# A change to a kernel

A Trainium2 kernel in raw Bass. Each change is traced through the code before it is run; then its result is given, and at the end why.

## The inputs

From the reference program:

~~~python
D_MODEL = 1024
BATCH = 1
SEQ = 256
DEPTH = 1
D_MIX = 512
N_BRANCH = 3
GLA_HEADS = 4
GLA_DK = 64
GLA_DV = 128
GLA_RANK = 16
GLA_TAU = 16.0
GLA_CHUNK = 64
POOL_WINDOWS = (2, 4, 8, 16)
POOL_GROUPS = 4
POOL_GC = D_MIX // POOL_GROUPS
MOBA_HEADS = 8
MOBA_DH = D_MIX // MOBA_HEADS
MOBA_BLOCK = 256
MOBA_TOPK = 3
MOBA_QBLOCK = 128
D_FF = -(-8 * D_MODEL // (3 * 256)) * 256
EPS = 1e-6
NEG = -1e30
IN_SIZES = (GLA_HEADS * GLA_DK, GLA_HEADS * GLA_DK, GLA_HEADS * GLA_DV, GLA_RANK,
            GLA_HEADS * GLA_DV, D_MIX, D_MIX, D_MIX, D_MIX, N_BRANCH * D_MODEL)
D_IN = sum(IN_SIZES)
CHUNK = 64
NEG_BIG = -1e30
HG_HEADS = 8
HG_DK = 128
HG_DV = 128
HG_QK = HG_HEADS * HG_DK
HG_W = HG_HEADS * HG_DV
ML_HEADS = 4
ML_DQK = 128
ML_DV = 256
ML_CONV = 4
ML_QK = ML_HEADS * ML_DQK
ML_W = ML_HEADS * ML_DV
MB_HEADS = 16
MB_P = 64
MB_GROUPS = 4
MB_N = 128
MB_CONV = 4
MB_W = MB_HEADS * MB_P
MB_CONV_DIM = MB_W + 2 * MB_GROUPS * MB_N
D_FF_2 = 2816
FFN_CONV = 3
def setup_inputs(seed=0):
    out = dict(first_inputs(seed))
    for name, value in second_inputs(seed + 1).items():
        if name != "x":
            out[name + "_2"] = value
    return out
def setup_inputs(seed=0):
    import zlib
    import numpy as np
    out = dict(_drawn_inputs(seed))
    spreads = {}
    factors = {'hg_norm_g_2': 7.161,
     'ml_conv_b_2': 8.0,
     'ml_norm_g_2': 7.109,
     'mb_conv_b_2': 6.664,
     'mb_d_2': 4.949,
     'mb_norm_g_2': 3.735,
     'ffn_conv_b_2': 6.475,
     'norm2_g_2': 5.228}
    for name, (base, spread) in spreads.items():
        noise = np.random.default_rng([zlib.crc32(name.encode()), seed]).standard_normal(out[name].shape)
        drawn = base * np.exp(spread * noise) if base else spread * noise
        out[name] = jnp.asarray(drawn.astype(out[name].dtype))
    for name, factor in factors.items():
        out[name] = (out[name] * factor).astype(out[name].dtype)
    return out
~~~

## The kernel

This version passes the check below. Parts that the changes do not touch are left out, as marked.

~~~python
import concourse.bass as bass
from concourse import mybir
from contextlib import ExitStack
import numpy as np
F32 = mybir.dt.float32
F32R = mybir.dt.float32r
I32 = mybir.dt.int32
ACT = mybir.ActivationFunctionType
ALU = mybir.AluOpType
AX = mybir.AxisListType
T = 256
D = 1024
# ... lines 13 to 21 left out
MQ, MK, MV = 12, 16, 20
# ... lines 23 to 33 left out
PAIRS1 = (
# ... lines 35 to 37 left out
    + [("B", "copy", MQ + 2 * j, 0.125) for j in range(2)]
    + [("B", "copy", MK + 2 * j, 1.0) for j in range(2)]
    + [("A", "copyA", MV + j, 2) for j in range(2)]
# ... lines 41 to 117 left out
def program(nc, ctx, stream, xt, cols, consts, masks, g1w, g2w, poolw, rows_w, rows, gains, out):
# ... lines 119 to 121 left out
    def S(name):
        if name not in sems:
            sems[name] = ctx.enter_context(nc.semaphore(name))
        return sems[name]
# ... lines 126 to 129 left out
    HF = sb("HF", [128, KT, T])
# ... lines 131 to 135 left out
    P = sb("P", [128, POOL_TILES, T])
# ... lines 137 to 141 left out
    SC = sb("SC", [128, 128])
# ... lines 143 to 163 left out
    def _(sp):
# ... lines 165 to 175 left out
        for name, dst, src in (("G1W", G1W, g1w), ("G2W", G2W, g2w), ("PLW", PLW, poolw), ("RW", RW, rows)):
# ... lines 177 to 189 left out
    def bank(n):
        return pm[:, n * 512:(n + 1) * 512]
# ... lines 192 to 274 left out
        form, kind, at, arg = spec
# ... lines 276 to 293 left out
        form, kind, at, arg = spec
# ... lines 295 to 430 left out
    def stat(n, i):
        at = 88 + 10 * (n % 3) + i
        return SC[:, at:at + 1]
# ... lines 434 to 459 left out
    def post_dve(dve, n, use):
        gain = words(POST_GAIN[n], 0, D)
# ... lines 462 to 511 left out
    def load_sqrt(act):
        link(act, act.activation(SC[:, 123:124], SC[:, 125:126], ACT.Sqrt))
# ... lines 514 to 522 left out
    eps1, eps4, one, eps16 = (SC[:, 127:128], SC[:, 126:127], SC[:, 125:126], SC[:, 124:125])
    def words(tile, start, n):
        return P[:, :, :].rearrange("p a t -> p (a t)")[:, tile * T + start:tile * T + start + n]
    def head_of(m, h):
        return C[:, CHEAD + 15 - h:CHEAD + 15 - h + m]
    def row_sel(rows, h, n=128, at=0):
        return C[at:at + rows, CIDENT + at + h:CIDENT + at + h + 1].to_broadcast([rows, n])
    def gated(r):
        if r == 0:
            return dict(nt=2, hp=2, dk=64, q=P[:, GQ:GQ + 2, :], k=P[:, GK:GK + 2, :], b=HF[:, 0:2, :], d=HF[:, 2:4, :],
                        z=(HF[:, 4:6, :], HF[:, 6:8, :]), s=HF[:, 4:6, :], l=HF[:, 2:4, :], A=34, o=GQ, r=GR, v=lambda v, h: words(GV + 2 * v, h * 128, 128),
                        scale=1.0 / 16, y=0, gain="gla_norm")
        h0 = 4 * (r - 1)
        return dict(nt=4, hp=1, dk=128, q=P[:, HQ + h0:HQ + h0 + 4, :], k=P[:, HK:HK + 4, :] if r == 1 else U[:, 6:10, :], b=P[:, HFG + h0:HFG + h0 + 4, :],
                    d=HF[:, 0:4, :], z=(HF[:, 4:8, :], U[:, 10:14, :]), s=HF[:, 4:8, :] if r == 1 else P[:, LQ:LQ + 4, :],
                    l=HF[:, 0:4, :] if r == 1 else P[:, LK:LK + 4, :], A=None, o=HQ + h0, r=HG + h0,
                    v=lambda v, h: words(HI + 4 * v, (h0 + h) * 128, 128), scale=1.0, y=h0, gain="hg_norm")
# ... lines 540 to 542 left out
        at = score_slot(g, h) * 384
# ... lines 544 to 547 left out
    def gated_a(g):
        return words(g["A"], 0, 1536) if g["A"] is not None else U[:, 0:6, :].rearrange("p a t -> p (a t)")
# ... lines 550 to 560 left out
    def gated_pe(pe, r, st):
# ... lines 562 to 567 left out
        for n in range(9):
# ... lines 569 to 582 left out
            for h in range(4):
                tile, j = divmod(h, g["hp"])
                rows = slice(j * g["dk"], (j + 1) * g["dk"])
                at_h = b0 + score_slot(g, h) * 256
                if n == 1:
                    i = pe.matmul(pm[:, at_h:at_h + 128], z[rows, tile, 0:128],
                                  z[rows, tile, 128:256], start=True, stop=True)
                    continue
                for u in range(2):
                    if n == 2:
                        at = u * 128
                        i = pe.matmul(pm[0:64, at_h + at + 64:at_h + at + 128], z[rows, tile, at:at + 64],
                                      z[rows, tile, at + 64:at + 128], start=True, stop=True)
# ... lines 596 to 598 left out
                    i = pe.matmul(pm[:, at_h + u * 128:at_h + u * 128 + 128], lhs[rows, tile, at],
                                  rhs[rows, tile, at], start=True, stop=True)
# ... lines 601 to 698 left out
            link(dve, dve.tensor_scalar(g["k"], g["k"], -0.25, 0.25, ALU.mult, ALU.add))
        dve.scalar_tensor_tensor(z, logits, -1.0, logits, ALU.mult, ALU.min).then_inc(S("gate_abs"), 1)
    def gated_decay_dve(dve, r, tiles):
        g = gated(r)
        z, l, logits = g["s"], g["l"], gated_logits(g, r)
        if tiles.start == 0:
            dve.wait_ge(S("gate_log"), r + 1)
            link(dve, dve.scalar_tensor_tensor(l, logits, 0.0, z, ALU.min, ALU.subtract))
        for t in range(tiles.start, tiles.stop):
            i = dve.tensor_tensor_scan(g["b"][:, t, :], one.to_broadcast([128, 256]), l[:, t, :], 0.0, ALU.mult, ALU.add)
            if t < g["nt"] - 1:
                link(dve, i)
            else:
                i.then_inc(S("gated_inputs_ready"), 1)
                dve.wait_ge(S("gated_inputs_ready"), r + 1)
    def gated_dve(dve, r, st):
        g = gated(r)
        A = gated_a(g).rearrange("p (h j t) -> p h j t", h=4, j=3)
        def take(n):
            dve.wait_ge(S("scores_ready"), 9 * r + n + 1)
            ps = pm[:, 1024 * (n % 2):1024 * (n % 2) + 1024].rearrange("p (h u t) -> p h u t", h=4, u=2)
            if n == 0:
                i = dve.tensor_tensor(A[:, :, 0::2, :], ps, level_mask(7, F32), ALU.mult)
            else:
                if n == 4:
                    taken_scores(dve, r, 3)
                i = dve.copy_predicated(A[:, :, 0::2, :], level_mask(n - 2, I32), ps)
            i.then_inc(S("scores_masked"), 1)
            taken_scores(dve, r, n)
        def y_low(r):
            g = gated(r)
            o = P[:, g["o"]:g["o"] + 4, :]
            dve.wait_ge(S("gated_y_hi"), r + 1)
            dve.tensor_tensor(Y[:, 8 + g["y"]:12 + g["y"], :], o, Y[:, g["y"]:g["y"] + 4, :].bitcast(F32), ALU.subtract)\
               .then_inc(S("gated_y_done"), 1)
        def differences(n, g=g):
            half = LEVELS[n]
            b, d = blocks(g["b"], half), blocks(g["d"], half)
            dve.tensor_tensor(d, b, b[:, :, half - 1:half].to_broadcast(list(b.shape)), ALU.subtract).then_inc(S("gated_diff_ready"), 1)
        if r < 2:
            differences(0)
        for n in range(8):
            half = LEVELS[n]
            z, q, k = blocks(g["z"][n % 2], half), blocks(g["q"], half), blocks(g["k"], half)
            dve.wait_ge(S("gated_exp"), 2 * (8 * r + n) + 2)
            dve.tensor_tensor(z[:, :, half:], z[:, :, half:], q[:, :, half:], ALU.mult).then_inc(S("gated_z_ready"), 1)
            dve.tensor_tensor(z[:, :, :half], z[:, :, :half], k[:, :, :half], ALU.mult).then_inc(S("gated_z_ready"), 1)
            if n < 7:
                differences(n + 1)
            if r == 2 and n == 0:
                y_low(1)
            if n in MASKED:
                take(n)
            if r == 1 and n == 3:
                wait_evac(dve, BLK2 + 7)
                gated_gates_dve(dve, 2)
            if r == 1 and n in (5, 6):
                gated_decay_dve(dve, 2, (slice(0, 2), slice(2, 4))[n - 5])
            st.go(1 if n + 1 in LEVEL_SLOTS[r] else 0)
        take(8)
        dve.wait_ge(S("gated_r_tanh"), r + 1)
        link(dve, dve.scalar_tensor_tensor(GD(g), GD(g), 1.0, P[:, g["r"]:g["r"] + 4, :], ALU.add, ALU.mult))
        dve.wait_ge(S("gated_o_copied"), r + 1)
        o = P[:, g["o"]:g["o"] + 4, :]
        link(dve, dve.scalar_tensor_tensor(o, o, col(g["gain"]), GD(g), ALU.mult, ALU.mult))
        if r == 1:
            differences(0, gated(2))
        st.go(1)
        dve.wait_ge(S("gated_rms"), r + 1)
        dve.reciprocal(SM[0:4, 256:512], SM[0:4, 0:256]).then_inc(S("gated_rsqrt"), 1)
        st.go(1)
        dve.wait_ge(S("gated_norm_spread"), r + 1)
        dve.tensor_tensor(o, o, pm[:, 1536:2560].rearrange("p (a t) -> p a t", a=4), ALU.mult).then_inc(S("gated_y_ready"), 1)
        if r != 1:
            y_low(r)
    def head_rows(h):
        return slice(64 * (h % 2), 64 * (h % 2) + 64), h // 2
    def probs(h):
        return HF[:, :, :].rearrange("p a t -> p (a t)")[:, (h % 2) * 384:(h % 2) * 384 + 384]
    def turned_probs(h):
# ... lines 779 to 791 stand in the diff
                pe.wait_ge(S("moba_probs"), n)
                if n >= 2:
                    pe.wait_ge(S("moba_turned_copied"), n - 1)
# ... lines 795 to 808 stand in the diff
            i = pe.matmul(pm[:, g * 256:g * 256 + 256], PLW[:, g * 128:g * 128 + 128], P[:, PU + g, :], start=True, stop=True)
        i.then_inc(S("pool_mm"), 1)
    def moba_act(act, st):
        st.go(1)
        for n in range(10):
            if n < 8:
                p = probs(n)
                for u in range(2):
                    at = slice(0, 128) if u == 0 else slice(128, 384)
                    act.wait_ge(S("moba_max"), 2 * n + u + 1)
                    act.activation(p[:, at], p[:, at], ACT.Exp, bias=SC[:, 72 + 2 * n + u:73 + 2 * n + u],
                                   accum_out=SC[:, 88 + 2 * n + u:89 + 2 * n + u]).then_inc(S("moba_exp"), 1)
            st.go(1)
            if 1 <= n < 9:
# ... lines 823 to 831 stand in the diff
        act.wait_ge(S("pool_mm"), 1)
        for g in range(4):
            act.activation(Y[:, 4 + g, :], pm[:, g * 256:g * 256 + 256], ACT.Identity, scale=col("pool_scale", g))\
               .then_inc(S("pool_y_hi"), 1)
    def pool_dve(dve, g):
        u, a = P[:, PU + g, :], P[:, g, :]
        link(dve, dve.tensor_copy(a, u))
        for n in range(g + 1):
            src, dst = (P[:, g, :], P[:, 7, :]) if n % 2 == 0 else (P[:, 7, :], P[:, g, :])
            lag = 1 << n
            link(dve, dve.tensor_tensor(dst[:, lag:], src[:, lag:], src[:, :T - lag], ALU.add))
            link(dve, dve.tensor_copy(dst[:, :lag], src[:, :lag]))
        s = P[:, 7, :] if g % 2 == 0 else P[:, g, :]
        link(dve, dve.tensor_tensor(s[:, 0:16], s[:, 0:16], C[:, CINV + 16 * g:CINV + 16 * g + 16], ALU.mult))
        link(dve, dve.tensor_scalar(s[:, 16:], s[:, 16:], 1.0 / (2 << g), None, ALU.mult))
        dve.tensor_tensor(u, s, u, ALU.subtract).then_inc(S("pool_p"), 1)
        dve.wait_ge(S("pool_p"), g + 1)
    def moba_dve(dve, st):
        st.go(1)
# ... lines 851 to 857 stand in the diff
                for u in range(2):
                    at = slice(0, 128) if u == 0 else slice(128, 384)
                    dve.tensor_reduce(SC[:, 72 + 2 * n + u:73 + 2 * n + u], p[:, at], AX.X, ALU.max, negate=True)\
                       .then_inc(S("moba_max"), 1)
            st.go(1)
            if n < 8:
                den = SC[:, 88 + 2 * n:90 + 2 * n]
                dve.wait_ge(S("moba_exp"), 2 * n + 2)
                link(dve, dve.reciprocal(den, den))
                dve.tensor_scalar(p[:, 0:128], p[:, 0:128], den[:, 0:1], None, ALU.mult)
                dve.tensor_scalar(p[:, 128:384], p[:, 128:384], den[:, 1:2], None, ALU.mult).then_inc(S("moba_probs"), 1)
            if n % 2 and n < 8:
                pool_dve(dve, n // 2)
        for b in range(2):
            dve.wait_ge(S("moba_y_hi"), b + 1)
            dve.tensor_tensor(Y[:, 24 + 2 * b:26 + 2 * b, :], bank(3 + b).rearrange("p (a t) -> p a t", a=2),
                              Y[:, 16 + 2 * b:18 + 2 * b, :].bitcast(F32), ALU.subtract).then_inc(S("y1_ready"), 1)
        for g in range(4):
            dve.wait_ge(S("pool_y_hi"), 2 * (g // 2) + 2)
            dve.scalar_tensor_tensor(Y[:, 12 + g, :], pm[:, g * 256:g * 256 + 256], col("pool_scale", g),
                                     Y[:, 4 + g, :].bitcast(F32), ALU.mult, ALU.subtract).then_inc(S("y1_ready"), 1)
    def rows_pe(pe, st):
        pe.wait_ge(S("rows_w_loaded"), 16)
        for k in range(KT):
            i = pe.matmul(bank(4)[0:68, 0:256], words(ROWS_W, k * 68, 68), HF[:, k, :], start=k == 0, stop=k == KT - 1)
        i.then_inc(S("rows_projected"), 1)
        st.go(2)
        pe.wait_ge(S("rows_ready"), 1)
        for v in range(2):
            at = slice(v * 128, v * 128 + 128)
            pe.matmul(bank(2)[:, v * 4:v * 4 + 4], LR[:, 2, at], C[32:36, CIDENT + 32:CIDENT + 36], start=True, stop=True)
            pe.matmul(bank(3)[:, v * 16:16 + v * 16], DR[:, 1, at], C[0:16, CIDENT:CIDENT + 16], start=True, stop=True)
            i = pe.matmul(bank(3)[:, 32 + v * 16:48 + v * 16], DR[:, 0, at], C[0:16, CIDENT:CIDENT + 16], start=True, stop=True)
        i.then_inc(S("columns_ready"), 1)
    def rows_act(act, st):
        act.wait_ge(S("rows_projected"), 1)
        act.activation(LR[:, 0, :], bank(4)[32:36, 0:256], ACT.Identity, bias=RW[32:36, 0:1]).then_inc(S("rows_biased"), 1)
        act.activation(LR[:, 1, :], bank(4)[64:68, 0:256], ACT.Identity, bias=RW[64:68, 1:2]).then_inc(S("rows_biased"), 1)
        act.activation(DR[:, 0, :], bank(4)[0:16, 0:256], ACT.Identity, bias=RW[0:16, 2:3]).then_inc(S("rows_biased"), 1)
        act.activation(RW[0:16, 4:5], RW[0:16, 3:4], ACT.Exp).then_inc(S("rows_biased"), 1)
        st.go(1)
        act.wait_ge(S("rows_abs"), 2)
        link(act, act.activation(LR[:, 4, :], LR[:, 4, :], ACT.Exp))
        link(act, act.activation(DR[:, 3, :], DR[:, 3, :], ACT.Exp))
        act.activation(LR[:, 4, :], LR[:, 4, :], ACT.Ln, bias=one[32:36]).then_inc(S("rows_log"), 1)
        act.activation(DR[:, 3, :], DR[:, 3, :], ACT.Ln, bias=one[0:16]).then_inc(S("rows_log"), 1)
        st.go(1)
        act.wait_ge(S("columns_ready"), 1)
        act.activation(SC[:, 0:8], bank(2)[:, 0:8], ACT.Copy).then_inc(S("columns_copied"), 1)
        act.activation(SC[:, 8:72], bank(3)[:, 0:64], ACT.Copy).then_inc(S("columns_copied"), 1)
        act.activation(LR[:, 5, :], LR[:, 5, :], ACT.Exp, scale=-1.0).then_inc(S("exp_minus_m"), 1)
        act.wait_ge(S("rows_ready"), 1)
        for (hi, lo), src in SPREADS:
            for to, frm in SPREAD_COLUMNS:
                act.activation(RF[hi, to], src[:, frm], ACT.Copy).then_inc(S("spread_hi"), 1)
    def rows_dve(dve, st):
        dve.wait_ge(S("rows_biased"), 4)
        dve.scalar_tensor_tensor(LR[:, 4, :], LR[:, 1, :], -1.0, LR[:, 1, :], ALU.mult, ALU.min).then_inc(S("rows_abs"), 1)
        dve.scalar_tensor_tensor(DR[:, 3, :], DR[:, 0, :], -1.0, DR[:, 0, :], ALU.mult, ALU.min).then_inc(S("rows_abs"), 1)
        st.go(1)
        dve.wait_ge(S("rows_log"), 2)
        link(dve, dve.scalar_tensor_tensor(LR[:, 4, :], LR[:, 1, :], 0.0, LR[:, 4, :], ALU.min, ALU.subtract))
        link(dve, dve.tensor_tensor_scan(LR[:, 1, :], one[32:36].to_broadcast([4, 256]), LR[:, 4, :], 0.0, ALU.mult, ALU.add))
        link(dve, dve.tensor_tensor(LR[:, 2, :], LR[:, 0, :], LR[:, 1, :], ALU.subtract))
        link(dve, dve.memset(LR[:, 0, :], 0.0))
        link(dve, dve.tensor_tensor_scan(LR[:, 3, :], LR[:, 2, :], LR[:, 0, :], 0.0, ALU.max, ALU.add))
        link(dve, dve.tensor_tensor(LR[:, 5, :], LR[:, 1, :], LR[:, 3, :], ALU.add))
        link(dve, dve.tensor_scalar(LR[:, 3, :], LR[:, 3, :], -1.0, None, ALU.mult))
        link(dve, dve.scalar_tensor_tensor(DR[:, 0, :], DR[:, 0, :], 0.0, DR[:, 3, :], ALU.max, ALU.add))
        link(dve, dve.tensor_scalar(DR[:, 3, :], DR[:, 0, :], RW[0:16, 4:5], -1.0, ALU.mult, ALU.mult))
        dve.tensor_tensor_scan(DR[:, 1, :], one[0:16].to_broadcast([16, 256]), DR[:, 3, :], 0.0, ALU.mult, ALU.add).then_inc(S("rows_ready"), 1)
        dve.wait_ge(S("rows_ready"), 1)
        st.go(1)
        for n, ((hi, lo), src) in enumerate(SPREADS):
            for u, (to, frm) in enumerate(SPREAD_COLUMNS):
                dve.wait_ge(S("spread_hi"), 2 * n + u + 1)
                dve.tensor_tensor(RF[lo, to], src[:, frm], RF[hi, to].bitcast(F32), ALU.subtract).then_inc(S("spread_lo"), 1)
    SPREADS = (((slice(32, 36), slice(96, 100)), LR[:, 3, :]), ((slice(0, 16), slice(64, 80)), DR[:, 1, :]))
    SPREAD_COLUMNS = ((slice(0, 256), slice(0, 256)), (slice(256, 384), slice(128, 256)))
    def spread_row(pe, dst, n, last):
# ... lines 938 to 940 left out
    def mlstm_pe(pe, st):
        for h in range(5):
# ... lines 943 to 957 left out
            if h:
                n = h - 1
                w = words(EW, 768 + (n % 2) * 384, 384)
# ... lines 961 to 965 left out
                for j in range(2):
                    o = bank(3 + n % 2)[:, j * 256:j * 256 + 256]
                    at = n * 256 + j * 128
                    pe.matmul(o, words(LV, at, 128), w[:, 0:256], start=True, stop=False)
                    i = pe.matmul(o[:, 128:256], words(LV + 4, at, 128), w[:, 256:384], start=False, stop=True)
# ... lines 971 to 978 left out
        pe.wait_ge(S("lm_comb"), 1)
        for h in range(4):
            i = pe.matmul(pm[:, h * 256:h * 256 + 256], row_sel(4, h, at=32), LR[:, 2, :], start=True, stop=True)
        i.then_inc(S("lm_spread"), 1)
    def mlstm_act(act, st):
        for b in range(2):
            if b == 0:
                act.wait_ge(S("gated_y_done"), 3)
            act.activation(HF[:, 4 * b:4 * b + 4, :], P[:, LQ + 4 * b:LQ + 4 * b + 4, :], ACT.Tanh, scale=0.5).then_inc(S("lm_tanh"), 1)
        for h in range(4):
            st.go(1)
            e = words(EW, (h % 2) * 384, 384)
            act.wait_ge(S("lm_scores"), h + 1)
            if h >= 2:
                act.wait_ge(S("lm_w"), 2 * (h - 1))
            for v in range(2):
                at = slice(0, 256) if v == 0 else slice(256, 384)
                act.activation(e[:, at], bank(1)[:, at], ACT.Exp, bias=SC[:, v * 4 + h:v * 4 + h + 1]).then_inc(S("lm_exp"), 1)
            st.go(1)
            act.wait_ge(S("lm_h"), h + 1)
            if h == 0:
                act.wait_ge(S("lm_silu"), 2)
            else:
                act.wait_ge(S("lm_sums"), h)
            o = bank(3 + h % 2).rearrange("p (a t) -> p a t", a=2)
            act.activation(HF[:, 2 * h:2 * h + 2, :], o, ACT.Copy).then_inc(S("lm_h_copied"), 1)
            act.activation(P[:, EW + 6:EW + 8, :], o, ACT.Square).then_inc(S("lm_h_copied"), 1)
        load_sqrt(act)
        act.wait_ge(S("lm_ms"), 1)
        act.activation(LR[:, 1, :], LR[:, 1, :], ACT.Sqrt, bias=eps4[32:36], scale=4.0 / 256).then_inc(S("lm_rms"), 1)
        st.go(W_MLSTM[0] + LAST_O + 2 - st.p)
        for b in range(2):
            act.wait_ge(S("lm_y"), b + 1)
            act.activation(Y[:, 16 + 4 * b:20 + 4 * b, :], HF[:, 4 * b:4 * b + 4, :], ACT.Copy).then_inc(S("lm_y_hi"), 1)
            st.go(1)
    def mlstm_dve(dve, st):
        for b in range(2):
            dve.wait_ge(S("lm_tanh"), b + 1)
            x = P[:, LQ + 4 * b:LQ + 4 * b + 4, :]
            dve.scalar_tensor_tensor(x, HF[:, 4 * b:4 * b + 4, :], 1.0, x, ALU.add, ALU.mult).then_inc(S("lm_silu"), 1)
        for h in range(4):
            st.go(1)
            e, w = words(EW, (h % 2) * 384, 384), words(EW, 768 + (h % 2) * 384, 384)
            if h >= 2:
                dve.wait_ge(S("lm_h"), h - 1)
            for v in range(2):
                at = slice(0, 256) if v == 0 else slice(256, 384)
                dve.wait_ge(S("lm_exp"), 2 * h + v + 1)
                dve.scalar_tensor_tensor(w[:, at], bank(0)[:, at], 0.25 * 128 ** -0.5, e[:, at], ALU.mult, ALU.mult).then_inc(S("lm_w"), 1)
            st.go(1)
        dve.wait_ge(S("lm_sums"), 4)
        dve.wait_ge(S("exp_minus_m"), 1)
        a, b, c = (LR[:, n, :] for n in range(3))
        link(dve, dve.tensor_copy(a, bank(2)[32:36, 0:256]))
        link(dve, dve.scalar_tensor_tensor(a, a, -1.0, a, ALU.mult, ALU.max))
        link(dve, dve.tensor_tensor(a, a, LR[:, 5, :], ALU.max))
        link(dve, dve.reciprocal(a, a))
        link(dve, dve.tensor_tensor(b, bank(2)[32:36, 256:512], a, ALU.mult))
        dve.tensor_tensor(b, b, a, ALU.mult).then_inc(S("lm_ms"), 1)
        dve.wait_ge(S("lm_rms"), 1)
        link(dve, dve.reciprocal(c, b))
        dve.tensor_tensor(c, c, a, ALU.mult).then_inc(S("lm_comb"), 1)
        st.go(1)
        dve.wait_ge(S("lm_spread"), 1)
        wait_evac(dve, W_MLSTM[0] + LAST_O, ("act_taken",))
        for h in range(4):
            for j in range(2):
                t = HF[:, 2 * h + j, :]
                link(dve, dve.scalar_tensor_tensor(t, t, col("ml_norm", j), pm[:, h * 256:h * 256 + 256], ALU.mult, ALU.mult))
            if h % 2:
                b = h // 2
                t = HF[:, 4 * b:4 * b + 4, :]
                dve.scalar_tensor_tensor(t, P[:, LO + 4 * b:LO + 4 * b + 4, :], 1.0, t, ALU.add, ALU.mult).then_inc(S("lm_y"), 1)
                if b == 0:
                    st.go(1)
        st.go(1)
        for b in range(2):
            dve.wait_ge(S("lm_y_hi"), b + 1)
            dve.tensor_tensor(Y[:, 24 + 4 * b:28 + 4 * b, :], HF[:, 4 * b:4 * b + 4, :], Y[:, 16 + 4 * b:20 + 4 * b, :].bitcast(F32),
                              ALU.subtract).then_inc(S("lm_y_done"), 1)
# ... lines 1059 to 1064 stand in the diff
            if g >= 2:
                pe.wait_ge(S("mb_cb"), g - 1)
            b = bank(g % 2)
            pe.matmul(b[:, 0:256], P[:, XB + g, 0:128], P[:, XC + g, :], start=True, stop=True)
            pe.matmul(b[:, 256:384], P[:, XB + g, 128:256], P[:, XC + g, 128:256], start=True, stop=True).then_inc(S("mb_bc"), 1)
        for n in range(4):
            v, q = divmod(n, 2)
            if n >= 2:
                pe.wait_ge(S("mb_xt"), n - 1)
            for j in range(4):
                i = pe.transpose(bank(2 + n % 2)[:, j * 128:j * 128 + 128], P[:, XS + 4 * q + j, v * 128:v * 128 + 128], ident)
            i.then_inc(S("mb_xtp"), 1)
        pe.wait_ge(S("mb_xt"), 4)
        pe.wait_ge(S("mb_cb"), 4)
        for h in range(17):
            if h < 16:
                if h >= 2:
# ... lines 1082 to 1096 stand in the diff
            i = pe.matmul(bank(4)[0:4, 0:256], head_of(4, t // 2), P[:, TMP + t, :], start=t == 0, stop=t == 7)
        i.then_inc(S("mb_sums"), 1)
        st.go(1)
        pe.wait_ge(S("mb_rsqrt"), 1)
        for g in range(4):
            i = pe.matmul(pm[:, g * 256:g * 256 + 256], row_sel(4, g), SM[0:4, 256:512], start=True, stop=True)
        i.then_inc(S("mb_spread"), 1)
    def ssd_act(act, st):
        for n, at in enumerate((XB, XS, XZ)):
            if n == 0:
                act.wait_ge(S("lm_y_done"), 2)
            else:
                act.wait_ge(S("mb_silu"), 2 * n)
            for b in range(2):
                act.activation(P[:, TMP + 4 * b:TMP + 4 * b + 4, :], P[:, at + 4 * b:at + 4 * b + 4, :], ACT.Tanh, scale=0.5).then_inc(S("mb_tanh"), 1)
        for g in range(4):
            act.wait_ge(S("mb_bc"), g + 1)
            act.activation(cb_words(g), bank(g % 2)[:, 0:384], ACT.Copy, scale=0.25).then_inc(S("mb_cb"), 1)
        act.wait_ge(S("mb_silu"), 6)
        for n in range(4):
            v, q = divmod(n, 2)
# ... lines 1118 to 1127 stand in the diff
            i.then_inc(S("mb_relu"), 1)
            act.wait_ge(S("mb_relu"), h + 1)
            act.activation(e, e, ACT.Exp, scale=-1.0).then_inc(S("mb_exp"), 1)
            st.go(1)
        for b in range(2):
            act.wait_ge(S("mb_u"), b + 1)
            act.activation(P[:, TMP + 4 * b:TMP + 4 * b + 4, :], P[:, XS + 4 * b:XS + 4 * b + 4, :], ACT.Square).then_inc(S("mb_squares"), 1)
        load_sqrt(act)
        act.wait_ge(S("mb_sums"), 1)
        act.activation(SM[0:4, 0:256], bank(4)[0:4, 0:256], ACT.Sqrt, bias=eps16[0:4], scale=1.0 / 256).then_inc(S("mb_rms"), 1)
        st.go(1)
        act.wait_ge(pair_done, Y0_READ)
        for b in range(2):
            act.wait_ge(S("mb_yn"), b + 1)
            act.activation(Y[:, 4 * b:4 * b + 4, :], P[:, XS + 4 * b:XS + 4 * b + 4, :], ACT.Copy).then_inc(S("mb_y_hi"), 1)
            st.go(1)
    def ssd_dve(dve, st):
        for n, at in enumerate((XB, XS, XZ)):
            for b in range(2):
                dve.wait_ge(S("mb_tanh"), 2 * n + b + 1)
                x = P[:, at + 4 * b:at + 4 * b + 4, :]
                dve.scalar_tensor_tensor(x, P[:, TMP + 4 * b:TMP + 4 * b + 4, :], 1.0, x, ALU.add, ALU.mult).then_inc(S("mb_silu"), 1)
        for g in range(4):
            dve.wait_ge(S("mb_cb"), g + 1)
            cb = cb_words(g).rearrange("p (b t) -> p b t", b=3)[:, 0::2, :]
            tri = CR[:, 128:256].bitcast(F32).unsqueeze(1).to_broadcast([128, 2, 128])
# ... lines 1154 to 1173 stand in the diff
        for b in range(2):
            x = P[:, XS + 4 * b:XS + 4 * b + 4, :]
            dve.tensor_tensor(x, x, P[:, XZ + 4 * b:XZ + 4 * b + 4, :], ALU.mult).then_inc(S("mb_u"), 1)
        dve.wait_ge(S("mb_rms"), 1)
        dve.reciprocal(SM[0:4, 256:512], SM[0:4, 0:256]).then_inc(S("mb_rsqrt"), 1)
        st.go(1)
        dve.wait_ge(S("mb_spread"), 1)
        for t in range(8):
            x = P[:, XS + t, :]
            i = dve.scalar_tensor_tensor(x, x, col("mb_norm", t), pm[:, (t // 2) * 256:(t // 2) * 256 + 256], ALU.mult, ALU.mult)
            if t % 4 == 3:
                i.then_inc(S("mb_yn"), 1)
            else:
                link(dve, i)
        st.go(1)
        dve.wait_ge(S("mb_yn"), 2)
        for b in range(2):
            dve.wait_ge(S("mb_y_hi"), b + 1)
            dve.tensor_tensor(Y[:, 8 + 4 * b:12 + 4 * b, :], P[:, XS + 4 * b:XS + 4 * b + 4, :], Y[:, 4 * b:4 * b + 4, :].bitcast(F32),
                              ALU.subtract).then_inc(S("mb_y_done"), 1)
    F0 = [FFN1, FFN2]
    def up_pe(pe, b, p, slot, g, rewrite=None):
        pe.wait_ge(lo_ready, p + 1)
        if not (isinstance(g, int) and g < 2):
            pe.wait_ge(S("up_taken" if b else "up_product"), g - 1)
        if rewrite is not None:
            first_pair(pe, slot, rewrite)
            return
        for half in range(2):
            for k in range(KT):
                at = k * 256 + half * 128
                done = three_passes(pe, pp[slot][:, half * 256:half * 256 + 256], [u[:, slot, at:at + 128] for u in (whi, wlo)],
                                    [u[:, k, :] for u in (XH, XL)], k == 0, k == KT - 1)
        done.then_inc(pair_done, 1)
    def down_pe(pe, b, p, slot, j, parity):
        pe.wait_ge(lo_ready, p + 1)
        first = isinstance(j, int) and j == 0
        last = isinstance(j, int) and j == FT // 2 - 1
        if last:
            for h, c in ORDER_DOWN:
                for kk in range(2):
                    if (h, c) == (0, 0):
                        pe.wait_ge(S("hidden_ready"), FT * b + FT - 1 + kk)
                    done = hidden_passes(pe, acc(h, c), slot, 2 * parity + kk, h, kk * 1024 + c * 512, False, kk == 1)
                if (h, c) != (1, 1):
                    done.then_inc(S("acc_done"), 1)
            done.then_inc(pair_done, 1)
            return
        for kk in range(2):
            pe.wait_ge(S("hidden_ready"), 2 * j + (FT * b + 1 + kk))
            for h, c in ORDER_DOWN:
                done = hidden_passes(pe, acc(h, c), slot, 2 * parity + kk, h, kk * 1024 + c * 512, first and kk == 0, False)
        done.then_inc(pair_done, 1)
    def hidden_passes(pe, dst, slot, y, h, at, first, last):
        t = slice(h * 128, h * 128 + 128)
        pe.matmul(dst, Y[:, y, t], whi[:, slot, at:at + 512], start=first, stop=False, skip_group_check=True)
        pe.matmul(dst, Y[:, y, t], wlo[:, slot, at:at + 512], start=False, stop=False, skip_group_check=True)
        return pe.matmul(dst, Y[:, 4 + y, t], whi[:, slot, at:at + 512], start=False, stop=last, skip_group_check=True)
    def ffn_pe(pe, b, rewrite):
        f = F0[b]
        for g in range(2):
            up_pe(pe, b, f + g, (f + g) % RING, g, rewrite if g == 0 else None)
        up_pe(pe, b, f + 2, (f + 2) % RING, 2)
        up_pe(pe, b, f + 3, (f + 3) % RING, 3)
        down_pe(pe, b, f + 4, (f + 4) % RING, 0, 0)
        with pe.Fori(0, 4) as i:
            p, s = i * 6 + (f + 5), f + 5
            up_pe(pe, b, p, s % RING, i * 4 + 4)
            up_pe(pe, b, p + 1, (s + 1) % RING, i * 4 + 5)
            down_pe(pe, b, p + 2, (s + 2) % RING, i * 2 + 1, 1)
            up_pe(pe, b, p + 3, (s + 3) % RING, i * 4 + 6)
            up_pe(pe, b, p + 4, (s + 4) % RING, i * 4 + 7)
            down_pe(pe, b, p + 5, (s + 5) % RING, i * 2 + 2, 0)
        up_pe(pe, b, f + 29, (f + 29) % RING, 20)
        up_pe(pe, b, f + 30, (f + 30) % RING, 21)
        down_pe(pe, b, f + 31, (f + 31) % RING, 9, 1)
        down_pe(pe, b, f + 32, (f + 32) % RING, 10, 0)
    def temps(par):
        return [P[:, 16 + 4 * par + n, :] for n in range(4)]
    def fcol(name, k):
# ... lines 1254 to 1391 left out
    def _(act):
# ... lines 1393 to 1429 left out
        act.dma_start(words(ROWS_W, 0, KT * 68), rows_w).then_inc(S("rows_w_loaded"), 16)
        act.dma_start(words(POST_GAIN[1], 0, D), gains[0]).then_inc(S("gain_loaded"), 16)
# ... lines 1432 to 1437 left out
        act.dma_start(words(POST_GAIN[3], 0, D), gains[1]).then_inc(S("gain_loaded"), 16)
# ... lines 1439 to 1478 left out
        act.dma_start(words(POST_GAIN[6], 0, D), gains[2]).then_inc(S("gain_loaded"), 16)
# ... lines 1480 to 1482 left out
    def _(dve):
        st = Stream(dve, "dve")
        for n, v in ((127, EPS), (126, 4 * EPS), (125, 1.0), (124, 16 * EPS)):
            dve.memset(SC[:, n:n + 1], v).then_inc(S("scalars_set"), 1)
# ... lines 1487 to 1572 left out
        gain = words(POST_GAIN[6], 0, D)
# ... lines 1574 to 1644 left out
def kernel(**inputs):
# ... lines 1646 to 1650 left out
    head_rows = np.zeros((68, 8), np.float32)
    head_rows[32:36, 0], head_rows[64:68, 1] = i["ml_gate_b_2"][0][:4], i["ml_gate_b_2"][0][4:]
    head_rows[0:16, 2], head_rows[0:16, 3] = i["mb_dt_bias_2"][0], i["mb_a_log_2"][0]
# ... lines 1654 to 1656 left out
    arrays = {
# ... lines 1658 to 1666 left out
        "rows": head_rows,
# ... lines 1668 to 1675 left out
~~~

## The check

Each version is built for the chip and then run in the instruction-level simulator with its race detector on. The run must end, and the outputs must be finite and agree with the reference within bounds. A version can fail by a data race, a semaphore race, a deadlock, NaN or inf, wrong values, a read of memory that it has not written, or a refusal by the build. The simulator fills memory that was never written with NaN and refuses most reads of bytes that still belong to an earlier tile. The race detector takes semaphore waits and drains, with what follows from them, as order. Queue order serves between TensorE's matmuls and transposes, except in the row-tile case below; on another engine it does not order a compute instruction's write after an earlier compute instruction's read, whatever the distance. It also counts as data races, when nothing orders them, two engines on one PSUM bank and 32-partition quadrant, reads included; two matmuls from different row tiles of one tiling mode into one bank and quadrant; and two Pool instructions in which different Q7 cores both read or both write the same 16 partitions, the cores being counted from each operand's start partition. A wait on an engine's compute instruction covers its earlier compute instructions. Most reads of SBUF or PSUM bytes last written under another tensor's name are refused, padding included.

## Change 1, to the kernel above

~~~diff
--- before.py
+++ after.py
@@ -779,13 +779,15 @@
         return words(4, (h % 2) * 384, 384)
     def moba_pe(pe, st):
         for n in range(10):
-            if n < 8:
-                rows, tile = head_rows(n)
-                q, k = P[rows, MQ + tile, :], P[rows, MK + tile, :]
-                if n >= 2:
-                    pe.wait_ge(S("moba_biased"), n - 1)
-                pe.matmul(bank(n % 2)[:, 0:128], q[:, 0:128], k[:, 0:128], start=True, stop=True)
-                pe.matmul(bank(n % 2)[:, 128:384], q[:, 128:256], k, start=True, stop=True).then_inc(S("moba_scores"), 1)
+            if n < 8 and n % 2 == 0:
+                if n:
+                    pe.wait_ge(S("moba_biased"), n)
+                for v in range(2):
+                    for h in (n, n + 1):
+                        rows, tile = head_rows(h)
+                        i = pe.matmul(bank(h % 2)[:, 128 * v:128 + 256 * v], P[rows, MQ + tile, 128 * v:128 + 128 * v],
+                                      P[rows, MK + tile, 0:128 + 128 * v], start=True, stop=True)
+                i.then_inc(S("moba_scores"), 1)
             st.go(1)
             if 1 <= n < 9:
                 p = probs(n - 1)
@@ -795,14 +797,15 @@
                 for j in range(3):
                     i = pe.transpose(bank(2)[:, j * 128:j * 128 + 128], p[:, j * 128:j * 128 + 128], ident)
                 i.then_inc(S("moba_turned"), 1)
-            if n >= 2:
-                h = n - 2
-                rows, tile = head_rows(h)
-                w = turned_probs(h)
-                pe.wait_ge(S("moba_turned_copied"), h + 1)
-                o = bank(3 + tile // 2)[rows, (tile % 2) * 256:(tile % 2) * 256 + 256]
-                pe.matmul(o, words(MV, h * 64, 64), w[:, 0:256], start=True, stop=False)
-                pe.matmul(o[:, 128:256], words(MV + 2, h * 64, 64), w[:, 256:384], start=False, stop=True).then_inc(S("moba_o"), 1)
+            if n >= 3 and n % 2:
+                pe.wait_ge(S("moba_turned_copied"), n - 1)
+                for v in range(2):
+                    for h in (n - 3, n - 2):
+                        rows, tile = head_rows(h)
+                        o = bank(3 + tile // 2)[rows, (tile % 2) * 256 + 128 * v:(tile % 2) * 256 + 256]
+                        i = pe.matmul(o, words(MV + 2 * v, h * 64, 64), turned_probs(h)[:, 256 * v:256 + 128 * v],
+                                      start=v == 0, stop=v == 1)
+                i.then_inc(S("moba_o"), 1)
         pe.wait_ge(S("pool_p"), 4)
         pe.wait_ge(S("moba_biased"), 8)
         for g in range(4):
@@ -823,9 +826,9 @@
                 h = n - 1
                 act.wait_ge(S("moba_turned"), h + 1)
                 if h >= 2:
-                    act.wait_ge(S("moba_o"), h - 1)
+                    act.wait_ge(S("moba_o"), h // 2)
                 act.activation(turned_probs(h), bank(2)[:, 0:384], ACT.Copy).then_inc(S("moba_turned_copied"), 1)
-        act.wait_ge(S("moba_o"), 8)
+        act.wait_ge(S("moba_o"), 4)
         for b in range(2):
             act.activation(Y[:, 16 + 2 * b:18 + 2 * b, :], bank(3 + b).rearrange("p (a t) -> p a t", a=2), ACT.Copy)\
                .then_inc(S("moba_y_hi"), 1)
@@ -851,7 +854,9 @@
         for n in range(10):
             if n < 8:
                 p = probs(n)
-                dve.wait_ge(S("moba_scores"), n + 1)
+                dve.wait_ge(S("moba_scores"), n // 2 + 1)
+                if n >= 2:
+                    dve.wait_ge(S("moba_turned"), n - 1)
                 dve.scalar_tensor_tensor(p, C[:, CPAST:CPAST + 384], 2.0 ** -(n + 1), bank(n % 2)[:, 0:384],
                                          ALU.mult, ALU.add).then_inc(S("moba_biased"), 1)
                 dve.wait_ge(S("moba_biased"), n + 1)
@@ -1059,6 +1064,8 @@
     TMP, CB, MW = 24, 48, 8
     def cb_words(g):
         return words(CB, g * 384, 384) if g < 3 else words(MW, 1536, 384)
+    def decayed(h):
+        return words(MW, (h % 4) * 384, 384)
     def ssd_pe(pe, st):
         pe.wait_ge(S("mb_silu"), 4)
         for g in range(4):
@@ -1082,15 +1089,17 @@
                     pe.wait_ge(S("mb_relu"), h - 1)
                 spread_row(pe, bank(h % 2), h, True).then_inc(S("mb_decay"), 1)
                 st.go(1)
-            if h:
-                n = h - 1
-                w = words(MW, 768 + (n % 2) * 384, 384)
-                pe.wait_ge(S("mb_w"), 2 * n + 2)
-                if n >= 4 and n % 2 == 0:
-                    pe.wait_ge(S("mb_y"), n // 2 - 1)
-                o = bank(2 + (n // 2) % 2)[64 * (n % 2):64 * (n % 2) + 64, 0:256]
-                pe.matmul(o, words(TMP, n * 64, 64), w[:, 0:256], start=True, stop=False)
-                pe.matmul(o[:, 128:256], words(TMP + 4, n * 64, 64), w[:, 256:384], start=False, stop=True).then_inc(S("mb_o"), 1)
+            if h and h % 2 == 0:
+                pair = h // 2 - 1
+                pe.wait_ge(S("mb_w"), 2 * h)
+                if pair >= 2:
+                    pe.wait_ge(S("mb_y"), pair - 1)
+                for v in range(2):
+                    for n in (h - 2, h - 1):
+                        o = bank(2 + pair % 2)[64 * (n % 2):64 * (n % 2) + 64, 128 * v:256]
+                        i = pe.matmul(o, words(TMP + 4 * v, n * 64, 64), decayed(n)[:, 256 * v:256 + 128 * v],
+                                      start=v == 0, stop=v == 1)
+                i.then_inc(S("mb_o"), 1)
         for t in range(8):
             if t % 4 == 0:
                 pe.wait_ge(S("mb_squares"), t // 4 + 1)
@@ -1118,10 +1127,10 @@
             act.wait_ge(S("mb_xtp"), n + 1)
             act.activation(words(TMP, v * 1024 + q * 512, 512), bank(2 + n % 2), ACT.Copy).then_inc(S("mb_xt"), 1)
         for h in range(16):
-            e = words(MW, (h % 2) * 384, 384)
+            e = decayed(h)
             act.wait_ge(S("mb_decay"), h + 1)
-            if h >= 2:
-                act.wait_ge(S("mb_w"), 2 * (h - 1))
+            if h >= 4:
+                act.wait_ge(S("mb_o"), h // 2 - 1)
             for v in range(2):
                 at = slice(0, 256) if v == 0 else slice(256, 384)
                 i = act.activation(e[:, at], bank(h % 2)[:, at], ACT.Relu, bias=SC[:, 8 + v * 16 + h:9 + v * 16 + h], scale=-1.0)
@@ -1154,20 +1163,18 @@
             dve.scalar_tensor_tensor(cb, tri, -1.0, cb, ALU.is_ge, ALU.mult).then_inc(S("mb_cb_causal"), 1)
         for h in range(17):
             if h < 16:
-                e, w = words(MW, (h % 2) * 384, 384), words(MW, 768 + (h % 2) * 384, 384)
+                e = decayed(h)
                 if h % 4 == 0:
                     dve.wait_ge(S("mb_cb_causal"), h // 4 + 1)
-                if h >= 2:
-                    dve.wait_ge(S("mb_o"), h - 1)
                 for v in range(2):
                     at = slice(0, 256) if v == 0 else slice(256, 384)
                     dve.wait_ge(S("mb_exp"), h + 1)
-                    dve.scalar_tensor_tensor(w[:, at], e[:, at], SC[:, 40 + v * 16 + h:41 + v * 16 + h],
+                    dve.scalar_tensor_tensor(e[:, at], e[:, at], SC[:, 40 + v * 16 + h:41 + v * 16 + h],
                                              cb_words(h // 4)[:, at], ALU.mult, ALU.mult).then_inc(S("mb_w"), 1)
                 st.go(1)
             if h and h % 2 == 0:
                 t = h // 2 - 1
-                dve.wait_ge(S("mb_o"), h)
+                dve.wait_ge(S("mb_o"), h // 2)
                 x = P[:, XS + t, :]
                 dve.scalar_tensor_tensor(x, x, col("mb_d", t), bank(2 + t % 2)[:, 0:256], ALU.mult, ALU.add).then_inc(S("mb_y"), 1)
         dve.wait_ge(S("mb_y"), 8)
~~~

### Trace

1. Hunks in order.
 - `moba_pe` scores: heads issued in pairs at even n. Banks 0 and 1, P tiles MQ/MK, `moba_biased`, `moba_scores` (8 increments become 4).
 - `moba_pe` values: pairs at odd n from 3. Banks 3 and 4, `moba_turned_copied`, `moba_o` (8 become 4).
 - `moba_act`: waits on `moba_o` become h // 2 and 4.
 - `moba_dve`: wait on `moba_scores` becomes n // 2 + 1; new wait on `moba_turned`.
 - `decayed(h)`: four slots of 384 words at tile MW.
 - `ssd_pe`: pairs at even h, banks 2 and 3, `mb_o` (16 become 8).
 - `ssd_act`: e is `decayed(h)`; the `mb_w` wait becomes an `mb_o` wait.
 - `ssd_dve`: product written in place; one `mb_o` wait removed, the other halved.

2. Score slices. v=0: output 0:128, q 0:128, k 0:128. v=1: output 128:384, q 128:256, k 0:256. These equal the removed operands. `start=True, stop=True` everywhere, so a cleared bit loses nothing. K is 64: even heads sit on rows 0-63, odd heads on rows 64-127. Could two row tiles meet in one bank? `bank(h % 2)` gives every even head bank 0 and every odd head bank 1, so each bank sees one row tile in this loop. Closed.

3. Score bank reuse. At n=2 PE waits `moba_biased` >= 2, heads 0 and 1 read out; at n=6, >= 6, heads 4 and 5. DVE increments once per head. Pool matmuls into banks 0 and 1 still wait for 8. At n=0, head 1 now precedes the first `st.go(1)`. Its q and k are the other rows of the same P tiles head 0 already reads. Earlier users of bank 1 are in partly omitted code; the printed DVE side has a gated block take its last scores before `gated_rsqrt`, on which the later norm work depends. The PE waits there are left out, so bank 1 at that moment rests on omitted lines.

4. DVE in MoBA. Head 0 and 1 wait `moba_scores` >= 1, heads 6 and 7 wait 4. Odd scores now arrive early, so does writing `probs(n)` still follow PE's transpose of `probs(n-2)`? PE transposes head n-2 in iteration n-1, reaching `moba_turned` = n-1, exactly the new wait. For n=3: head 1 turned gives 2. DVE's own old accesses are covered because that transpose waited on `moba_probs`. Closed.

5. Value slices. v=0: output 256 columns, weights MV, w 0:256, start. v=1: upper 128 columns, MV+2, w 256:384, stop. n=3 takes heads 0 and 1, n=9 takes 6 and 7. PE waits `moba_turned_copied` >= 2 and >= 8 respectively, both heads copied.

6. Two groups are now open at once in one bank: head 0 start, head 1 start, head 0 add, head 1 add. Does head 1's start clear head 0's bits? The PSUM page of the Trainium skill gives a zero region of the bank times the 32-partition quadrants written, and calls groups in different quadrants of one bank independent. Head 0 writes partitions 0-63, head 1 writes 64-127. Disjoint quadrants, so head 0's second product adds. The next tile's start clears bits over finished columns only, not data. K is 128, so no separate row tiles arise; these are column tiles. A group check exists, as `skip_group_check=True` in the FFN shows; its granularity is not printed. This remains a small risk.

7. `turned_probs` has two slots. ACT head 2 needs head 0's read finished: `moba_o` >= 1 covers heads 0 and 1. Head 3: 1. Head 6: 3, covering 4 and 5. Head 7: 3. The final wait is 4, equal to the total for n=3,5,7,9.

8. Is there a cycle? PE n=3 turns head 2 after copied >= 2, then issues the values of heads 0 and 1, also needing copied >= 2. ACT copies head 2 after turned 3 and `moba_o` 1, both available. PE n=4 turns head 3 after copied 3; ACT copies it after turned 4 and `moba_o` 1. PE n=5 turns head 4 after copied 4, then issues the second value pair, which ACT's head 4 awaits. The pattern repeats to n=9. PE's stronger `moba_biased` >= n needs DVE's iteration n-1 only up to its first instruction. The previous PE iteration already waited for `moba_probs` = n-1, which DVE raises after the `st.go` just before that point, so no further stream step is demanded. DVE's new wait on `moba_turned` asks for PE iteration n-1, which for even n the old score wait already implied; for odd n, old score n also followed PE's iteration n-1. No cycle.

9. SSD slots. h%4 gives offsets 0, 384, 768, 1152, ending at 1536; `cb_words(3)` begins at 1536. No overlap, and it is the same total as the old e and w slots.

10. First ACT writes to the upper slots (h=2,3) formerly came from DVE. Are old accesses ordered? ACT waited `mb_silu` >= 6, covering earlier DVE work and, through `mb_tanh`, ACT's own earlier work. It also waited `mb_decay`, covering earlier PE work. DVE's later causal masks touch only cb words. Closed.

11. Slot reuse. ACT h=4 waits `mb_o` >= 1 (heads 0,1) and writes slot 0 of head 0. h=5 waits 1 for head 1. h=10 waits 4, heads 6 and 7, needing 6. h=15 waits 6, heads 10 and 11, needing 11. The PE read itself waited on `mb_w`, so DVE's access to the old slot is ordered too.

12. DVE in place: waits `mb_exp` >= h+1, then reads and writes the same range elementwise, 0:256 then 256:384. Identical offsets, no shifted overlap. PE h=2 waits `mb_w` >= 4, heads 0 and 1 with two increments each; h=16 waits 32, the total. The removed DVE wait guarded a separate w buffer that no longer exists; ACT's `mb_o` wait replaces it.

13. SSD output. h=2 is pair 0 in bank 2; h=6 is pair 2, again bank 2, and waits `mb_y` >= 1, meaning pair 0 was read. h=16 is pair 7, waiting `mb_y` >= 6, pair 5 read from bank 3. Even heads on partitions 0-63, odd on 64-127, so step 6 applies. DVE at h=2 waits `mb_o` >= 1, at h=16 waits 8, the total.

14. SSD cycle check. At even h PE waits for the same `mb_w` value as before, at odd h for less. ACT h=4 needs the pair issued in PE iteration 2, h=5 the same, h=6 iteration 4: always at least two iterations back. DVE's `mb_o` wait at even h points to PE iteration h, as before. No cycle. After the loop, ACT waits `mb_u`, which follows `mb_y` 8 and so all PE reads of tile MW.

15. Weighing. Slices, counts, slot reuse and stream order all close. The riskiest access is the pair of interleaved accumulation groups in one bank, closed by `[rows, ...]` and `64 * (n % 2)`, which put them in different quadrants. Residual doubt lies in the group check and omitted waits. The forecast is a pass.

Verdict before the run: it passes the check (chance of passing: 83 in 100).

### Result

The version passed the check. It also gave the right result on a Trainium2 chip.

## Why change 1 passed

A near version failed with a data race:

~~~text
RaceCondition: Single-core race (core 0)
WRITE(HF) without proper synchronization with prior op READ(HF) which is PE instruction #986, but this WRITE is only synchronized with PE instructions through #937.
Prior Instruction I-1181 :  PE Matmult wait:S[moba_turned_copied]>=1 out=[dt.float32@pm_set+1024:[[2560, 128], [1, 128]]] in=[dt.float32@C_set:[[1651, 128], [1, 128]], dt.float32@HF_set+384:[[2048, 128], [1, 128]]] start_tensor_calc=True stop_tensor_calc=True is_transpose=True tile_size=(128, 128) tile_position=(0, 0) 
[cut]
~~~

From that version to this one:

~~~diff
--- before.py
+++ after.py
@@ -856,4 +856,6 @@
                 p = probs(n)
                 dve.wait_ge(S("moba_scores"), n // 2 + 1)
+                if n >= 2:
+                    dve.wait_ge(S("moba_turned"), n - 1)
                 dve.scalar_tensor_tensor(p, C[:, CPAST:CPAST + 384], 2.0 ** -(n + 1), bank(n % 2)[:, 0:384],
                                          ALU.mult, ALU.add).then_inc(S("moba_biased"), 1)
~~~

The easiest place to break was the reuse of `probs(n)`, which has two slots in HF chosen by `h % 2`. PE turns head n-2 out of that slot in its iteration n-1. The removed code issued the scores of an odd head n in PE iteration n, after those transposes, so the score wait also ordered DVE's write. Now both heads of a pair are scored in the even iteration. For n=3, `moba_scores` >= 2 is signalled in PE iteration 2, before the same iteration turns head 1. `dve.wait_ge(S("moba_turned"), n - 1)` restores the order: at n=3 it asks for 2, raised on the last transpose of head 1.

The near version lacks exactly that wait. Its message names a WRITE of HF against a PE transpose reading `HF_set+384`, the odd slot, with `moba_turned_copied` >= 1, which is head 1 at n=2. The write is likely the `scalar_tensor_tensor` into `probs(3)`; the message does not print it. Even heads stay ordered by the score wait, since their scores are issued one iteration after the transposes. The deciding rule is the check's: semaphore waits, with what follows from them, give order between engines.

The interleaved sums hold because paired heads use partitions 0-63 and 64-127, and the PSUM page of the Trainium skill calls groups in different quadrants of one bank independent.

The trace in hindsight. Step 4 decided it: it asked whether the early odd scores still order the write after the transpose, and closed this with `moba_turned` = n-1, giving 2 at n=3. Step 15 nevertheless ranked the interleaved groups as riskiest, while the near version's run shows the race at the place of step 4. The result settles step 6's doubt about the group check, which accepted two open groups on disjoint partitions, and, for the simulator's check, step 3's doubt about earlier users of bank 1. Step 3 rested on left-out PE waits. The chip run gave the right result.

To carry over. When matmuls for two heads are issued together so that one signal comes earlier, check which earlier reads on that engine the old, later signal also covered, for each slot of the buffer the waiter then writes, odd and even heads separately.
